# A change to a kernel

A Trainium2 kernel in raw Bass. Each change is traced through the code before it is run; then its result is given, and at the end why.

## The inputs

From the reference program:

~~~python
D_MODEL = 1024
BATCH = 1
SEQ = 256
DEPTH = 4
DEC_BATCH = 8
DEC_SEQ = 16
PAST_LEN = 128
CHUNK = 64
N_META = 16
N_MIXERS = 3
N_A = (DEPTH + N_MIXERS - 1) // N_MIXERS
N_B = (DEPTH + N_MIXERS - 2) // N_MIXERS
N_C = DEPTH // N_MIXERS
N_HEADS = 16
N_KV_HEADS = 4
HEAD_DIM = D_MODEL // N_HEADS
GROUP = N_HEADS // N_KV_HEADS
IDX_HEADS = 8
IDX_DIM = 64
TOP_K_MAX = 256
Q_BLOCK = 128
NEG_INF = -1e30
N_BUCKETS = 32
MAX_DISTANCE = 128
D_RNN = D_MODEL
LRU_BLOCKS = 4
LRU_BLOCK = D_RNN // LRU_BLOCKS
CONV_B = 4
LRU_C = 8.0
CONV_C = 3
D_FF = -(-8 * D_MODEL // (3 * 256)) * 256
RMS_EPS = 1e-6
kernel_name = "hybrid_dsa_rglru_shortconv_stream_step"
~~~

The reference program's inputs, by name, type and shape:

~~~text
x_prompt: float32 [1, 256, 1024]
x_sample: float32 [8, 16, 1024]
cache_k: float32 [2, 8, 128, 4, 64]
cache_v: float32 [2, 8, 128, 4, 64]
cache_kidx: float32 [2, 8, 128, 64]
state_h: float32 [1, 8, 1024]
state_conv_b: float32 [1, 8, 3, 1024]
state_conv_c: float32 [1, 8, 2, 1024]
meta_tokens: float32 [16, 1024]
rel_bias: float32 [32, 16]
norm_mix: float32 [4, 1024]
norm_ffn: float32 [4, 1024]
norm_final: float32 [1024]
a_wq: float32 [2, 1024, 1024]
a_wk: float32 [2, 1024, 256]
a_wv: float32 [2, 1024, 256]
a_wo: float32 [2, 1024, 1024]
a_wiq: float32 [2, 1024, 512]
a_wik: float32 [2, 1024, 64]
a_wiw: float32 [2, 1024, 8]
b_wy: float32 [1, 1024, 1024]
b_by: float32 [1, 1024]
b_wx: float32 [1, 1024, 1024]
b_bx: float32 [1, 1024]
b_conv_w: float32 [1, 4, 1024]
b_conv_b: float32 [1, 1024]
b_wr: float32 [1, 4, 256, 256]
b_br: float32 [1, 1024]
b_wi: float32 [1, 4, 256, 256]
b_bi: float32 [1, 1024]
b_lam: float32 [1, 1024]
b_wo: float32 [1, 1024, 1024]
b_bo: float32 [1, 1024]
c_win: float32 [1, 1024, 3072]
c_conv_w: float32 [1, 3, 1024]
c_wo: float32 [1, 1024, 1024]
f_wg: float32 [4, 1024, 2816]
f_wu: float32 [4, 1024, 2816]
f_wd: float32 [4, 2816, 1024]
~~~

## The kernel

This version passes the check below. Parts that the changes do not touch are left out, as marked.

~~~python
from contextlib import ExitStack
import numpy as np
import concourse.bass as bass
from concourse import mybir
F32 = mybir.dt.float32
F32R = mybir.dt.float32r
BF16 = mybir.dt.bfloat16
ALU = mybir.AluOpType
ACT = mybir.ActivationFunctionType
D = 1024
CH = D // 128
META, SEQ = 16, 256
NP_TOK = META + SEQ
NB, NQ, PAST = 8, 16, 128
# ... lines 15 to 20 left out
CHUNK = 64
EPS = 1e-6
KEYS_S = PAST + NQ
KEYS_A = META + 2 * CHUNK
KEYS_B = NP_TOK
TOPK_P, TOPK_S = 64, 36
ROUNDS_P = TOPK_P // 8
PAD_S = -TOPK_S % 8
# ... lines 29 to 46 left out
    return k, sum(1 for kd, _ in REC[:k] if kd != "g")
# ... lines 48 to 51 left out
C_ID, C_DUP, C_D16, C_BSEL = 0, 128, 256, 272
NCONST = 280
# ... lines 54 to 56 left out
    runs = []
# ... lines 58 to 66 left out
LAYER_OF_A = [0, 3]
# ... lines 68 to 70 left out
    for gp in range(2):
# ... lines 72 to 78 left out
GROUPS = [core_groups(a) for a in range(2)]
ITEMS = [[it for g in GROUPS[a] for it in g] for a in range(2)]
N_IT = [len(i) for i in ITEMS]
IB = [0, N_IT[0]]
GROUP_OF = [[g for g, its in enumerate(GROUPS[a]) for _ in its] for a in range(2)]
LAST = [[max(n for n, h in enumerate(GROUP_OF[a]) if h == g) for g in range(len(GROUPS[a]))] for a in range(2)]
GB = [0, len(GROUPS[0])]
PROMPT = [[n for n, it in enumerate(ITEMS[a]) if it[0] == "prompt"] for a in range(2)]
PB = [0, len(PROMPT[0])]
def buffer_of(a, g):
    return (g - len(GROUPS[a]) // 2 * GROUPS[a][g][0][1]) % 2
def turn_uses(a):
    at, k = [], 0
    for its in GROUPS[a]:
        kind, _, what = its[0]
        for s in range(len(its)):
            if kind == "meta" or (kind == "prompt" and what[0]):
                at.append((k, 0, True))
                k += 1
            else:
                at.append((k, s % 2, s % 2 == 1))
                k += s % 2
    return at, k
USE, N_USE = zip(*[turn_uses(a) for a in range(2)])
UB = [0, N_USE[0]]
# ... lines 104 to 112 stand in the diff
        for its in GROUPS[a]:
            kind, of, what = its[0]
            if of != gp:
                continue
            if kind == "prompt":
                og.append((k + what[0], what[2] == 2))
                k += 2 if what[0] and what[2] else 0
# ... lines 120 to 125 left out
LAG_NORM, LAG_TURN, LAG_COPY, LAG_PV, LAG_HI, LAG_LO = 1, 3, 4, 5, 6, 7
WO_TAIL = 9
Q_LATE = 8
def dense_steps(a):
    half = N_IT[a] // 2
# ... lines 131 to 141 left out
def program(nc, w_all, x_t, params, consts, rel_t, st_b, st_h, st_c, ck_t, cki_t, cv,
            y_t, k_t, v_t, ki_t, h_o, cb_o, cc_o):
    ctx = ExitStack()
    with ctx:
        cursor = [nc.sbuf_base if not callable(nc.sbuf_base) else nc.sbuf_base()]
        cursor[0] = (cursor[0] + 63) // 64 * 64
        def at(name, shape, dt, offset):
            return nc.alloc_sbuf_tensor_at(name, shape, dt, offset=offset)
# ... lines 150 to 152 left out
        def sb(name, shape, dt=F32):
            t = at(name, shape, dt, cursor[0])
            cursor[0] += size(shape, dt)
            return t
# ... lines 157 to 159 left out
            def sb(self, name, shape, dt=F32):
                t = at(name, shape, dt, self.at)
                self.at += size(shape, dt)
                assert self.at <= self.end, (name, self.at - self.end)
                return t
        def sem(name):
            return ctx.enter_context(nc.semaphore(name))
# ... lines 167 to 176 left out
        rsq = cursor[0]
        v_p = at("v_p", [128, 2, 12, 32], F32, rsq)
# ... lines 179 to 181 left out
        cst = sb("cst", [128, NCONST])
# ... lines 183 to 191 left out
        h0a = sb("h0a", [128, CH, NB])
        small = sb("small", [128, 12, CH])
        kiw = sb("kiw", [128, T])
# ... lines 195 to 201 stand in the diff
        rel_row = sb("rel_row", [16, RELW])
        rh = cursor[0]
        h_hi, h_lo = sb("h_hi", [128, FCH, T], F32R), sb("h_lo", [128, FCH, T], F32R)
# ... lines 205 to 211 stand in the diff
        kz = R.sb("kz", [128, 2, 2, NP_TOK])
        k_s = R.sb("k_s", [128, NB, 2, KEYS_S])
        v_tok = R.sb("v_tok", [128, 5, 256])
        v_c = R.sb("v_c", [128, NB, 256])
# ... lines 216 to 224 stand in the diff
        qi_t = R.sb("qi_t", [128, 4, SEQ])
        qi_blk = R.sb("qi_blk", [128, NB, 128])
        kiz = R.sb("kiz", [128, 2, NP_TOK])
        NR = 4
        relu_p = [R.sb(f"relu_p{n}", [128, 2 * KEYS_A]) for n in range(NR)]
        relu_s = [R.sb(f"relu_s{n}", [128, KEYS_S]) for n in range(2)]
        w_blk = R.sb("w_blk", [128, NB, 128])
        w_exp = R.sb("w_exp", [128, 128])
        half_b, pt_bytes = CH * T * 2, 3 * 512 * 4
        assert pt_bytes <= half_b
        full_b = size([128, CH, T], F32)
        pt = [[at("pt00", [128, 3, 512], F32, rb + half_b), at("pt01", [128, 3, 512], F32, rb + full_b + half_b)],
              [at("pt10", [128, 3, 512], F32, ra), at("pt11", [128, 3, 512], F32, ra + pt_bytes)]]
        R = Region(rtemp, 4 * T * 4)
        NL = 5
        lg = [R.sb(f"lg{n}", [128, NP_TOK]) for n in range(NL)]
        nmx = R.sb("nmx", [128, 8])
        esum = R.sb("esum", [128, 8])
        rinv = R.sb("rinv", [128, 8])
        squared = [gate_s, up_s, silu_s, hid_s, sqsum, sq, std, rstd]
        yg = at("yg", [128, CH, T], F32, ra)
        R = Region(rh, hbytes)
# ... lines 247 to 255 left out
        R = Region(rh, hbytes)
# ... lines 257 to 260 left out
        assert cursor[0] <= nc.sbuf_usable_end, cursor[0]
        bank = [ctx.enter_context(nc.psum_tensor(f"bank{n}", [128, 512], F32)) for n in range(8)]
# ... lines 263 to 266 left out
        unit_used = sem("unit_used")
# ... lines 268 to 272 left out
        ss_done = sem("ss_done")
        std_ready = sem("std_ready")
        rstd_ready = sem("rstd_ready")
        silu_ready = sem("silu_ready")
        hid_ready = sem("hid_ready")
        hid_hi = sem("hid_hi")
# ... lines 279 to 285 stand in the diff
        set_up = sem("set_up")
        consts_made = sem("consts_made")
        pool_set = sem("pool_set")
# ... lines 289 to 295 left out
        relu_done = sem("relu_done")
        summed = sem("summed")
        wsum_done = sem("wsum_done")
# ... lines 299 to 311 stand in the diff
        rows_set, tap_ready = sem("rows_set"), sem("tap_ready")
        xc_fed = sem("xc_fed")
        gate_out = sem("gate_out")
# ... lines 315 to 325 left out
        def width(item):
            kind, _, what = item
            return (KEYS_A, KEYS_B)[what[0]] if kind == "prompt" else KEYS_S if kind == "sample" else META
        def turned(item):
            kind, _, what = item
            if kind == "prompt":
                return [META, META + 128] if what[0] else [META]
            return [0]
        def dense_bank(a, k):
# ... lines 335 to 344 stand in the diff
            return CH * (n - 1) + m
        def out_bank(t0, m):
            return bank[4 + m] if m < 4 else bank[(t0 + 16 + m) % 4]
        def aff(i, k, c):
            return c if i is None else i * k + c
        C0 = [0, 0, 0, META]
# ... lines 351 to 368 left out
        def out_views(a, g, dst):
            kind, gp, what = GROUPS[a][g][0]
            ps = bank[6 + OUT[a][g][0] % 2]
            rows = [slice(0, 64), slice(64, 128)]
# ... lines 373 to 388 left out
        def _(sp):
            def load(i, u, k):
# ... lines 391 to 393 left out
                src = w_all[u] if i is None else w_all[bass.ds(i * k + u, 1)].rearrange("o p n -> (o p) n")
                sp.dma_start(raw[:, s, :], src).then_inc(raw_in[s], 16)
# ... lines 396 to 401 left out
            for dst, src in ((cst, consts), (stb, st_b), (sth, st_h), (stc, st_c)):
                sp.dma_start(dst[:], src).then_inc(in_small, 16)
# ... lines 404 to 411 left out
            def load_halves(w):
                for n in range(8):
# ... lines 414 to 416 left out
                    src = w_all[m:m + 2, :, c:c + 512].rearrange("o p n -> p o n")
                    sp.dma_start(raw[:, u % RING, :].rearrange("p (o n) -> p o n", o=2), src).then_inc(raw_in[u % RING], 16)
# ... lines 419 to 424 left out
            for m in (0, 4):
                sp.wait_ge(y_ready, m + 2)
                sp.dma_start(y_t[:, m:m + 2, :], yg[:, m:m + 2, META:T]).then_inc(y_out, 16)
            sp.wait_ge(y_out, 16 * 4)
        @block.gpsimd
        def _(pool):
            pool.memset(ones[:], 1.0).then_inc(pool_set, 1)
            pool.memset(eps_c[:], EPS).then_inc(pool_set, 1)
            def zeros_of_scores():
                for v in (w_blk, kiz, qi_blk):
                    pool.memset(v[:], 0.0).then_inc(zeroed, 1)
# ... lines 436 to 450 stand in the diff
                for pr in range(2):
                    pool.dma_start(bias_s[:, pr, :], bass.AP(scratch.tensor, offset=8 * pr * RELW + RELW - 1 - (REL - PAST) - (KEYS_S - 1),
                                   ap=[[RELW, 8], [1, NQ], [1, KEYS_S]])).then_inc(in_bias, 16)
                    pool.dma_start(bias_m[:, pr, :], bass.AP(scratch.tensor, offset=8 * pr * RELW + RELW - 1 - REL - (META - 1),
                                   ap=[[RELW, 8], [1, NQ], [1, META]])).then_inc(in_bias, 16)
                pool.dma_start(v_c[:], cv[a]).then_inc(in_bias, 16)
            def load_keys(a):
                pool.dma_start(ki_s[0:64, :, 0:PAST], cki_t[a]).then_inc(in_cache, 16)
                pool.dma_start(ki_s[64:128, :, 0:PAST], cki_t[a]).then_inc(in_cache, 16)
                for pr in range(2):
                    pool.dma_start(k_s[:, :, pr, 0:PAST], ck_t[a][:, pr]).then_inc(in_cache, 16)
            def squares(n, m, tile):
                if tile is not None:
                    pool.wait_ge(evacuated, tile + 1)
                if m == 0:
                    pool.wait_ge(ss_done, n)
# ... lines 467 to 472 left out
            def histories(rows, first, step_, width, n):
                v = rows[:, :, first - width:first]
                return bass.AP(v.tensor, offset=v.offset, ap=[list(v.ap[0]), list(v.ap[1]), [step_, n], [1, width]])
            def rows_of_core(a):
                pool.wait_ge(in_bias, 96 * (a + 1))
                pool.wait_ge(vt_done, a + 1)
                def biased(j):
                    _, gp, (t, gi, r) = ITEMS[a][PROMPT[a][j]]
                    keys = width(ITEMS[a][PROMPT[a][j]])
                    pool.wait_ge(masks, 3 * a + 1 + t)
                    if j >= 3:
# ... lines 484 to 498 stand in the diff
                pool.wait_ge(in_small, 64)
                pool.tensor_copy(xe[:, :, XC_P:XCW].rearrange("p c (b w) -> p c b w", b=NB)[:, :, :, 0:3], stb[:]).then_inc(rows_set, 1)
                pool.wait_ge(rows_set, 2)
# ... lines 502 to 525 left out
                for what in (restart, scale, merge):
                    for m in range(0 if what is merge else 4, CH):
                        what(m)
# ... lines 529 to 534 left out
            for v in few:
# ... lines 536 to 540 left out
            for c, n, b in runs:
                pool.tensor_copy(rel_row[:, RELW - c - n:RELW - c], rel_sb[:, b:b + 1].to_broadcast([16, n])).then_inc(pool_set, 1)
            pool.wait_ge(pool_set, 4 + len(runs))
            pool.dma_start(scratch, rel_row[:]).then_inc(rel_out, 16)
# ... lines 545 to 551 stand in the diff
                    if a:
                        pool.wait_ge(unit_used, UNIT0[l])
                        zeros_of_scores()
# ... lines 555 to 561 stand in the diff
                    for gi in range(2):
                        rows = slice(64 * gi, 64 * gi + 64)
                        pool.dma_start(k_t[a][rows, :, 0:NP_TOK], kz[rows, gi, :, :]).then_inc(out_sem, 16)
                    for pr in range(2):
# ... lines 566 to 572 stand in the diff
                if l == 2:
                    pool.wait_ge(conv_ready, 3 * CH)
                    pool.tensor_copy(hist_c[:], histories(ce, CC_P, CC_S, 2, 1 + NB)).then_inc(hist, 1)
                    pool.wait_ge(hist, 3)
# ... lines 577 to 584 left out
        def _(pe):
            def unit(i, u, k, blocks, rhs, c0, ps, first, last, fed_from=None, cols=128, done=True, half=None, after=None):
# ... lines 587 to 590 left out
                for n, (b, kc) in enumerate(blocks):
# ... lines 592 to 596 left out
                    mm = pe.matmul(out, wl, hi[:, kc, c0:T], start=False, stop=(last and n == len(blocks) - 1))
                    if done and n == len(blocks) - 1:
                        mm.then_inc(unit_used, 1)
                    elif half is not None and n == len(blocks) - 1:
                        mm.then_inc(half, 1)
# ... lines 602 to 607 left out
            def sum_squares(n):
# ... lines 609 to 612 left out
                pe.matmul(bank[4][:, 0:T], ones[:], sqsum[:], start=True, stop=True).then_inc(ss_done, 1)
# ... lines 614 to 636 left out
            def attention(l, a):
# ... lines 638 to 657 left out
                for n, c in enumerate((META, META + 128, S0)):
                    mm = pe.transpose(bank[5][:, 8 * n:8 * n + 8], kiw[64:72, c:c + 128], cst[64:72, C_ID + 64:C_ID + 72])
# ... lines 660 to 670 left out
                def score(k):
# ... lines 672 to 682 left out
                    elif k % 2 == 0 and k < 28:
# ... lines 684 to 688 left out
                        pe.matmul(ps[:, 0:KEYS_S], qi_blk[:, b, :], ki_s[:, b, :], start=True, stop=True).then_inc(sc_done, 1)
                    elif k % 2 and 15 <= k < 31:
# ... lines 691 to 694 left out
                        pe.matmul(bank[4][:, 0:KEYS_S], w_blk[:, b, :], relu_s[b % 2][:], start=(b == 0),
                                  stop=(b == NB - 1)).then_inc(wsum_done, 1)
                def values_by_token():
                    pe.wait_ge(evacuated, t0 + 9)
                    pe.wait_ge(relu_done, 20 * (a + 1))
                    pe.wait_ge(v_spread, 2 * (a + 1))
                    for n in range(5):
                        for ch in range(2):
                            col = 256 * (n % 2) + 128 * ch
                            if n < 2:
                                src = v_f[:, ch, META + 128 * n:META + 128 * n + 128]
                            else:
                                src = v_p[:, ch, 4 * (n - 2):4 * (n - 2) + 4, :].rearrange("p b k -> p (b k)")
                            mm = pe.transpose(bank[5 + n // 2][:, col:col + 128], src, ident)
                    mm.then_inc(vt_done, 1)
# ... lines 710 to 717 left out
                def dense(k, b):
# ... lines 719 to 735 left out
                    mm = pe.matmul(out, wl, hi[:, kc, c0:T], start=False, stop=(kc == ends[1]))
                    if b == 7:
                        mm.then_inc(unit_used, 1)
                    elif k >= 4 and b == 3:
                        mm.then_inc(half_done, 1)
                def logits(n):
                    kind, gp, what = ITEMS[a][n]
# ... lines 743 to 745 left out
                    else:
                        pe.wait_ge(lg_ready, IB[a] + n - 1)
                    ps = logit_bank(a, n)[:, 0:keys]
                    if kind == "prompt":
                        t, gi, r = what
                        pe.wait_ge(evacuated, t0 + 9 + 4 * gp + r + 1)
                        mm = pe.matmul(ps, q_t[:, 4 * gp + r, 128 * t:128 * t + 128], kz[:, gi, gp, 0:keys], start=True, stop=True)
                    elif kind == "sample":
                        b = what
                        pe.wait_ge(masks, 3 * a + 3)
                        pe.wait_ge(evacuated, t0 + 9 + 4 * gp + 4)
                        pe.matmul(ps, sel_b[:, b, :], mask[2][:, 0:KEYS_S], start=True, stop=False)
                        mm = pe.matmul(ps, q_blk[:, gp, b, :], k_s[:, b, gp, :], start=False, stop=True)
                    else:
                        for gi in range(2):
                            mm = pe.matmul(ps, q_blk[:, gp, NB, :], kz[:, gi, gp, 0:META], start=(gi == 0), stop=(gi == 1))
                    mm.then_inc(lg_done, 1)
                def turn(n):
                    k, h, ends = USE[a][n]
                    g, s = GROUP_OF[a][n], slot_of(a, n)
                    if h == 0:
                        if k >= 2:
                            pe.wait_ge(pt_copied, UB[a] + k - 1)
# ... lines 769 to 779 stand in the diff
                        mm = pe.transpose(ps[:, 256:384], few[f % 2][:], ident)
                    if ends:
                        mm.then_inc(tr_done, 1)
                def values(g):
                    kind, gp, what = GROUPS[a][g][0]
# ... lines 785 to 812 stand in the diff
                    mm.then_inc(pv_done, 1)
                for n in range(N_IT[a] + LAG_PV + 1):
                    if n < N_IT[a]:
                        logits(n)
                    for k, b in DENSE[a][n]:
                        dense(k, b)
                    if 0 <= n - LAG_TURN < N_IT[a]:
                        turn(n - LAG_TURN)
                    for g, e in enumerate(LAST[a]):
                        if e + LAG_PV == n:
                            values(g)
                pe.wait_ge(o_ready, OB[a] + N_OUT[a])
                pe.wait_ge(lg_ready, IB[a] + N_IT[a])
# ... lines 826 to 876 left out
            for c in range(3):
                for n, v in enumerate((sqsum, gate_s)):
                    mm = pe.matmul(bank[4][:, 8 * c:8 * c + 8], v[:, META + 128 * c:META + 128 * c + 128], ones[:, 0:8],
                                   start=(n == 0), stop=(n == 1))
            mm.then_inc(ss_done, 1)
# ... lines 882 to 884 left out
            pe.matmul(bank[5][:, 0:T - META], ones[:], up_s[:, 0:T - META], start=True, stop=True).then_inc(rows_out, 1)
        @block.scalar
        def _(act):
# ... lines 888 to 890 left out
            def split(i, k, u):
# ... lines 892 to 894 left out
                if u >= RING:
                    act.wait_ge(unit_used, aff(i, k, u - RING + 1))
# ... lines 897 to 906 left out
            def rms(n):
                if n == 0:
                    act.wait_ge(pool_set, 2)
                act.wait_ge(ss_done, n + 1)
                nc.scalar.activation(std[:], bank[4][:, 0:T], ACT.Sqrt, bias=eps_c[:], scale=1.0 / D).then_inc(std_ready, 1)
            def residual(l, u_end, tile, dst, g):
                table(ACT.Sqrt)
                for m in range(CH):
# ... lines 915 to 918 left out
                    elif g == P_NFIN:
                        act.wait_ge(evacuated, tile + m + 1)
                        nc.scalar.activation(yg[:, m, :], x[:, m, :], ACT.Copy, scale=par[:, g, m:m + 1]).then_inc(gained, 1)
# ... lines 922 to 929 left out
            def ffn(l):
# ... lines 931 to 934 left out
                with act.Fori(0, FCH // 2) as i:
                    for j in range(2):
# ... lines 937 to 941 left out
                        dst = h_hi[:, bass.ds(i * 2 + j, 1), c0:T].rearrange("p o t -> p (o t)")
                        nc.scalar.activation(dst, hid_s[:, c0:T], ACT.Copy).then_inc(hid_hi, 1)
# ... lines 944 to 946 left out
            def attention(l, a):
# ... lines 948 to 952 left out
                def relu(r):
                    act.wait_ge(sc_done, 20 * a + r + 1)
                    src = bank[6 + r % 2]
                    if r < 12:
# ... lines 957 to 960 left out
                        dst = relu_p[s % NR][:, 0:keys]
                    else:
                        b = 8 * a + r - 12
                        if b >= 2:
                            act.wait_ge(wsum_done, b - 1)
                        keys = KEYS_S
                        dst = relu_s[b % 2][:]
                    nc.scalar.activation(dst, src[:, 0:keys], ACT.Relu).then_inc(relu_done, 1)
# ... lines 969 to 977 left out
                def exp(n):
                    keys = width(ITEMS[a][n])
                    act.wait_ge(lg_ready, IB[a] + n + 1)
                    b8 = n % 8
                    nc.scalar.activation(lg[n % NL][:, 0:keys], lg[n % NL][:, 0:keys], ACT.Exp, bias=nmx[:, b8:b8 + 1],
                                         scale=-1.0, accum_out=esum[:, b8:b8 + 1]).then_inc(ex_done, 1)
                def copies(n):
                    k = USE[a][n][0]
                    kind, gp, what = ITEMS[a][n]
                    g, s = GROUP_OF[a][n], slot_of(a, n)
                    p, ps = pt[gp][buffer_of(a, g)], bank[4 + k % 2]
# ... lines 989 to 1004 stand in the diff
                    act.wait_ge(pv_done, GB[a] + g + 1)
                    if g < 2:
                        act.wait_ge(out_sem, 16 * OUTS[l])
                    for src, dst in out_views(a, g, b_hi):
                        ins = nc.scalar.activation(dst, src, ACT.Copy)
                    ins.then_inc(o_hi, 1)
                start = [step_of(a, k, 0) for k in range(8)]
                for n in range(N_IT[a] + LAG_HI):
                    if 0 <= n - LAG_COPY < N_IT[a] and USE[a][n - LAG_COPY][2]:
                        copies(n - LAG_COPY)
                    for g, e in enumerate(LAST[a]):
                        if e + LAG_HI == n and OUT[a][g][1]:
                            high(g)
                    if n < N_IT[a]:
# ... lines 1019 to 1023 left out
            def recurrent(l):
# ... lines 1025 to 1033 left out
                def high(m):
                    act.wait_ge(conv_ready, m + 1)
                    nc.scalar.activation(b_hi[:, m, :], xc[:, m, :], ACT.Copy).then_inc(conv_hi, 1)
                def gate(w):
                    act.wait_ge(unit_used, u0 + rec_unit("g", w)[0] + 1)
# ... lines 1039 to 1057 left out
                def merged_high(m):
                    act.wait_ge(yh_ready, m + 1)
                    nc.scalar.activation(b_hi[:, m, :], y_b[:, m, :], ACT.Copy).then_inc(hy_hi, 1)
# ... lines 1061 to 1077 left out
            def conv(l):
                u0, t0 = UNIT0[l], TILE0[l]
                rms(2 * l)
                for m in range(CH):
# ... lines 1082 to 1084 left out
                    nc.scalar.activation(b_hi[:, m, :], hid_s[:], ACT.Copy).then_inc(conv_hi, 1)
# ... lines 1086 to 1112 left out
        def _(dve):
# ... lines 1114 to 1134 left out
            def scaled(dst, ps, c0=0, rows=128, src=None):
                src = ps[0:rows, 0:T - c0] if src is None else src
# ... lines 1137 to 1186 left out
            def attention(l, a):
                u0, t0 = UNIT0[l], TILE0[l]
                c0 = C0[l]
                rows = [slice(0, 64), slice(64, 128)]
# ... lines 1191 to 1200 left out
                def indexer_q(j):
                    ps = tile(1 + j)
                    if j == 0:
                        dve.wait_ge(zeroed, ZEROED * a + 3)
                    nc.vector.tensor_tensor(qi_t[:, j, :], ps[:, META:S0], rstd[:, META:S0], ALU.mult)
                    for par_, p in enumerate(rows):
                        c = 64 * par_ + NQ * j
                        ins = nc.vector.tensor_tensor(qi_blk[p, :, c:c + NQ], streams(ps[p, S0:T]), streams(rstd[p, S0:T]), ALU.mult)
                    ins.then_inc(evacuated, 1)
# ... lines 1210 to 1212 left out
                for par_, p in enumerate(rows):
                    ins = nc.vector.tensor_copy(kiz[p, par_, :], bank[4][p, 0:NP_TOK])
                ins.then_inc(aux_ready, 1)
                for par_ in range(2):
                    ins = nc.vector.tensor_tensor(
# ... lines 1218 to 1220 left out
                ins.then_inc(aux_ready, 1)
                nc.vector.tensor_copy(ki_s[:, :, PAST:KEYS_S], streams(bank[4][:, S0:T])).then_inc(step, 1)
# ... lines 1223 to 1227 left out
                diag = bass.AP(w_blk[:].tensor, offset=w_blk[:].offset, ap=[list(w_blk[:].ap[0]), [128 + NQ, NB], [1, NQ]])
# ... lines 1229 to 1234 left out
                def sums(r):
# ... lines 1236 to 1240 left out
                    for n, h in enumerate(heads):
                        src = relu_p[s % NR][:, keys * n:keys * n + keys]
                        if h == 0:
                            ins = nc.vector.tensor_scalar(w, src, w_tok[:, t, 0:1], None, ALU.mult)
                        else:
                            ins = nc.vector.scalar_tensor_tensor(out=w, in0=src, scalar=w_tok[:, t, h:h + 1], in1=w,
# ... lines 1247 to 1249 left out
                    ins.then_inc(summed, 1)
# ... lines 1251 to 1257 left out
                def mask_made(t):
                    nc.vector.tensor_scalar(mask[t][:], work[t][:], TAKEN, MASKED, ALU.not_equal, ALU.mult).then_inc(masks, 1)
                def keys_out(k):
                    ps = done(5 + k)
                    if k == 0:
                        dve.wait_ge(zeroed, ZEROED * a + 4)
                    if k < 2:
                        for gi, p in enumerate(rows):
                            nc.vector.tensor_tensor(kz[p, gi, k, :], ps[p, 0:S0], rstd[p, 0:S0], ALU.mult)
                        nc.vector.tensor_tensor(k_s[:, :, k, PAST:KEYS_S], streams(ps[:, S0:T]), streams(rstd[:, S0:T]),
# ... lines 1268 to 1270 left out
                def queries(dst, src, r):
                    return nc.vector.scalar_tensor_tensor(out=dst, in0=src, scalar=HD ** -0.5, in1=r, op0=ALU.mult, op1=ALU.mult)
                def queries_out(m, ps):
                    if m == 0:
                        dve.wait_ge(zeroed, ZEROED * a + 5)
                    gp, r = m // 4, m % 4
                    queries(q_t[:, m, :], ps[:, META - c0:S0 - c0], rstd[:, META:S0])
                    for gi, p in enumerate(rows):
                        c = 64 * gi + NQ * r
                        if not c0:
                            queries(q_blk[p, gp, NB, c:c + NQ], ps[p, 0:META], rstd[p, 0:META])
                        ins = queries(q_blk[p, gp, 0:NB, c:c + NQ], streams(ps[p, S0 - c0:T - c0]), streams(rstd[p, S0:T]))
                    ins.then_inc(evacuated, 1)
                def values_out():
                    dve.wait_ge(vt_done, a + 1)
                    nc.vector.tensor_copy(v_tok[:, 0:2, :].rearrange("p t c -> p (t c)"), bank[5][:])
# ... lines 1287 to 1293 stand in the diff
                                          .to_broadcast([128, 2, 4, META])).then_inc(v_spread, 1)
                split(None, 0, u0 + 5 + AHEAD)
                for r in range(8):
# ... lines 1297 to 1305 left out
                for _ in range(2):
# ... lines 1307 to 1309 left out
                for _ in range(4):
# ... lines 1311 to 1319 left out
                for _ in range(3):
# ... lines 1321 to 1323 left out
                for _ in range(2):
                    take(1)
                dve.wait_ge(wsum_done, NB * (a + 1))
                chain(nc.vector.memset(work[2][:, KEYS_S:KEYS_S + PAD_S], DUMMY))
                nc.vector.tensor_copy(work[2][:, 0:KEYS_S], bank[4][:, 0:KEYS_S]).then_inc(scores_copied, 1)
# ... lines 1329 to 1331 left out
                queries_out(2, done(11))
                for _ in range(2):
                    take(1)
# ... lines 1335 to 1347 stand in the diff
                        dve.wait_ge(biased_ready, PB[a] + j + 1)
                        bias = bm[j % 3][:, 0:keys]
                    elif kind == "sample":
                        bias = backwards(bias_s[:, gp, :])
                    else:
# ... lines 1353 to 1384 stand in the diff
                        ins = nc.vector.tensor_tensor(dst, src, hi.bitcast(F32), ALU.subtract)
                    ins.then_inc(o_ready, 1)
                def half_out(m):
                    if m % 2:
                        dve.wait_ge(unit_used, u0 + 17 + m // 2 + 1)
                    else:
                        dve.wait_ge(half_done, 4 * a + m // 2 + 1)
                    xm = x[:, m, c0:T]
                    nc.vector.tensor_tensor(xm, dense_bank(a, 4 + m)[:, 0:T - c0], xm, ALU.add).then_inc(evacuated, 1)
# ... lines 1394 to 1410 stand in the diff
                        if ends[k] + 1 == n:
                            if k < 4:
                                dve.wait_ge(unit_used, u0 + 13 + k + 1)
# ... lines 1414 to 1416 left out
                    for g, e in enumerate(LAST[a]):
                        if e + LAG_LO == n < N_IT[a] + LAG_LO - 1 and OUT[a][g][1]:
                            low(g)
                    for k in range(8):
                        if start[k] + 1 == n:
                            split(None, 0, u0 + 13 + k + AHEAD)
                    if n == 2:
                        take(1)
                    if n == 3:
                        mask_made(1)
                    if n in (4, 6, 8, 10, 12):
                        take(2)
# ... lines 1429 to 1432 left out
            def recurrent(l):
                u0, t0 = UNIT0[l], TILE0[l]
                rows = lambda v: v.rearrange("p (b w) -> p b w", b=NB)
                def copy_out(k, kind, m):
                    if kind == "g":
                        return
                    dve.wait_ge(unit_used, u0 + k + 1)
# ... lines 1440 to 1446 left out
                def taps(m):
# ... lines 1448 to 1456 left out
                    nc.vector.scalar_tensor_tensor(out=rows(xc[:, m, S0:T]), in0=rows(xe[:, m, XC_P:XCW])[:, :, 3:XC_S], scalar=cw(3),
                                                   in1=rows(cv[:, XC_P:XCW])[:, :, 0:NQ], op0=ALU.mult, op1=ALU.add).then_inc(conv_ready, 1)
# ... lines 1459 to 1498 left out
            def conv(l):
# ... lines 1500 to 1502 left out
                rows = lambda v: v.rearrange("p (b w) -> p b w", b=NB)
# ... lines 1504 to 1649 left out
    ins = {
        "w_all": _units(a),
        "x_t": _chunks(tokens).transpose(0, 2, 1),
        "params": _chunks(params),
        "consts": consts,
        "rel_t": a["rel_bias"].T,
# ... lines 1656 to 1662 left out
    ins = {k: np.ascontiguousarray(v) for k, v in ins.items()}
# ... lines 1664 to 1685 left out
~~~

## The check

Each version is built for the chip and then run in the instruction-level simulator with its race detector on. The run must end, and the outputs must be finite and agree with the reference within bounds. A version can fail by a data race, a semaphore race, a deadlock, NaN or inf, wrong values, a read of memory that it has not written, or a refusal by the build. The simulator fills memory that was never written with NaN and refuses most reads of bytes that still belong to an earlier tile. The race detector takes semaphore waits and drains, with what follows from them, as order. Queue order serves between TensorE's matmuls and transposes, except in the row-tile case below; on another engine it does not order a compute instruction's write after an earlier compute instruction's read, whatever the distance. It also counts as data races, when nothing orders them, two engines on one PSUM bank and 32-partition quadrant, reads included; two matmuls from different row tiles of one tiling mode into one bank and quadrant; and two Pool instructions in which different Q7 cores both read or both write the same 16 partitions, the cores being counted from each operand's start partition. A wait on an engine's compute instruction covers its earlier compute instructions. Most reads of SBUF or PSUM bytes last written under another tensor's name are refused, padding included.

## Change 1, to the kernel above

~~~diff
--- before.py
+++ after.py
@@ -104,9 +104,13 @@
 def slot_of(a, n):
     g = GROUP_OF[a][n]
     return n - (LAST[a][g] - len(GROUPS[a][g]) + 1)
-SLOT_COL = (0, 256, 128, 384)
+def fours(a, g):
+    return sum(len(its) == 4 for its in GROUPS[a][:g])
 def fourth(a, k):
     return [g for g, its in enumerate(GROUPS[a]) if len(its) == 4][k]
+FB = [0, fours(0, len(GROUPS[0]))]
+SLOT_COL = (0, 256, 128, 384)
+KR = META
 def out_groups(a):
     og, k = [], 0
     for gp in range(2):
@@ -195,7 +199,6 @@
         mask = [sb("mask_a", [128, KEYS_A], BF16), sb("mask_b", [128, KEYS_B], BF16),
                 sb("mask_s", [128, KEYS_S + PAD_S], BF16)]
         fin = sb("fin", [128, 8])
-        few = [sb(f"few{n}", [128, 128]) for n in range(2)]
         top8 = sb("top8", [128, 3, 8])
         w_tok = sb("w_tok", [128, 3, IH])
         rel_sb = sb("rel_sb", [16, 32])
@@ -205,7 +208,7 @@
         hbytes = cursor[0] - rh
         ident = cst[:, C_ID:C_ID + 128]
         bm = [at("bm0", [128, NP_TOK], F32, rsq), at("bm1", [128, NP_TOK], F32, rsq + 1088), sb("bm2", [128, NP_TOK])]
-        diag = [at(f"diag{n}", [128, 128], F32, rsq + 2176 + 512 * n) for n in range(4)]
+        few = [sb(f"few{n}", [128, 128]) for n in range(2)]
         R = Region(rh, hbytes)
         q_t = R.sb("q_t", [128, CH, SEQ])
         q_blk = R.sb("q_blk", [128, 2, NB + 1, 128])
@@ -216,9 +219,7 @@
         bias_p = R.sb("bias_p", [128, HEADS, NP_TOK])
         bias_s = R.sb("bias_s", [128, 2, KEYS_S])
         bias_m = R.sb("bias_m", [128, 2, META])
-        rk = R.at
         ki_s = R.sb("ki_s", [128, NB, KEYS_S])
-        few_t = [at(f"few_t{n}", [128, 512], F32, rk + 2048 * n) for n in range(2)]
         work = [R.sb("work_a", [128, KEYS_A]), R.sb("work_b", [128, KEYS_B]), R.sb("work_s", [128, KEYS_S + PAD_S])]
         R = Region(rb, buf_bytes)
         v_f = R.sb("v_f", [128, 2, T])
@@ -279,7 +280,7 @@
         in_x = [sem(f"in_x{n}") for n in range(CH // 2)]
         in_par, in_small, in_rel, in_cache = sem("in_par"), sem("in_small"), sem("in_rel"), sem("in_cache")
         in_bias = sem("in_bias")
-        zeroed, ZEROED = sem("zeroed"), 7 + NL
+        zeroed, ZEROED = sem("zeroed"), 5 + NL
         scores_copied = sem("scores_copied")
         half_done = sem("half_done")
         first_done = sem("first_done")
@@ -299,13 +300,11 @@
         masks = sem("masks")
         vt_done, vt_ready = sem("vt_done"), sem("vt_ready")
         lg_done, lg_ready = sem("lg_done"), sem("lg_ready")
-        ex_done, diag_ready = sem("ex_done"), sem("diag_ready")
-        rinv_ready, biased_ready = sem("rinv_ready"), sem("biased_ready")
+        ex_done, pn_ready, biased_ready = sem("ex_done"), sem("pn_ready"), sem("biased_ready")
         tr_done = sem("tr_done")
         pt_copied = sem("pt_copied")
         pv_done = sem("pv_done")
-        few_ready, few_copied = sem("few_ready"), sem("few_copied")
-        v_spread = sem("v_spread")
+        few_ready, v_spread, rinv_ready = sem("few_ready"), sem("v_spread"), sem("rinv_ready")
         o_hi, o_ready = sem("o_hi"), sem("o_ready")
         conv_ready, conv_hi = sem("conv_ready"), sem("conv_hi")
         gelu_ready, xb_ready = sem("gelu_ready"), sem("xb_ready")
@@ -335,10 +334,12 @@
             return bank[(TILE0[LAYER_OF_A[a]] + 13 + k % 2) % 4]
         def logit_bank(a, n):
             return bank[(TILE0[LAYER_OF_A[a]] + 15 + n % 2) % 4]
-        GROUPS4 = [sum(len(its) == 4 for its in GROUPS[a]) for a in range(2)]
-        FB = [0, GROUPS4[0]]
-        def fours(a, g):
-            return sum(len(its) == 4 for its in GROUPS[a][:g])
+        def few_upto(a, n):
+            return 4 * FB[a] + sum(ITEMS[a][i][0] != "meta" for i in range(n + 1))
+        def few_turned(a, g):
+            kind, gp, what = GROUPS[a][g][0]
+            t = pt[gp][buffer_of(a, g)]
+            return t[:, 2, 384:512] if kind == "prompt" and what[0] else t[:, 1, 128:256]
         def uses_upto(a, g):
             return UB[a] + USE[a][LAST[a][g]][0] + 1
         def acc_count(n, m):
@@ -436,15 +437,6 @@
             def zeros_of_core():
                 for v in (kz[:], q_blk[:]):
                     pool.memset(v, 0.0).then_inc(zeroed, 1)
-            def zeros_of_rows(a):
-                for v in lg:
-                    pool.memset(v[:], 0.0).then_inc(zeroed, 1)
-                pool.wait_ge(ss_done, 2 * LAYER_OF_A[a] + 1)
-                pool.memset(v_p[:], 0.0).then_inc(zeroed, 1)
-            def zeros_of_turned(a):
-                pool.wait_ge(wsum_done, NB * (a + 1))
-                pool.memset(few_t[0][:], 0.0)
-                pool.memset(few_t[1][:], 0.0).then_inc(zeroed, 1)
             def load_core(a):
                 pool.dma_start(bias_p[:], bass.AP(scratch.tensor, offset=RELW - 1 - (REL - META - 128) - (NP_TOK - 1),
                                                   ap=[[1, 128], [RELW, HEADS], [1, NP_TOK]])).then_inc(in_bias, 16)
@@ -484,15 +476,23 @@
                         pool.wait_ge(lg_ready, IB[a] + PROMPT[a][j - 3] + 1)
                     pool.tensor_tensor(bm[j % 3][:, 0:keys], backwards(bias_p[:, 4 * (2 * gp + gi) + r, 0:keys]), mask[t][:, 0:keys],
                                        ALU.add).then_inc(biased_ready, 1)
+                def few_keys(n):
+                    kind, gp, _ = ITEMS[a][n]
+                    if kind == "meta":
+                        return
+                    f, s = fours(a, GROUP_OF[a][n]), slot_of(a, n)
+                    if f >= 2:
+                        pool.wait_ge(tr_done, UB[a] + USE[a][LAST[a][fourth(a, f - 2)]][0] + 1)
+                    pool.wait_ge(rinv_ready, IB[a] + n + 1)
+                    c = 0 if kind == "prompt" else PAST
+                    pool.tensor_scalar(few[f % 2][:, 32 * s:32 * s + 16], lg[n % NL][:, c:c + 16], rinv[:, n % 8:n % 8 + 1], None,
+                                       ALU.mult).then_inc(few_ready, 1)
                 j = 0
                 for n in range(N_IT[a]):
                     while j < len(PROMPT[a]) and PROMPT[a][j] <= n + 2:
                         biased(j)
                         j += 1
-                    pool.wait_ge(rinv_ready, IB[a] + n + 1)
-                    if n >= 4:
-                        pool.wait_ge(tr_done, UB[a] + USE[a][n - 4][0] + 1)
-                    pool.tensor_scalar(diag[n % 4][:], ident, rinv[:, n % 8:n % 8 + 1], None, ALU.mult).then_inc(diag_ready, 1)
+                    few_keys(n)
             def recurrent(l):
                 pool.wait_ge(unit_used, UNIT0[l])
                 pool.memset(xe[:, :, 0:3], 0.0).then_inc(rows_set, 1)
@@ -545,7 +545,8 @@
             pool.wait_ge(rel_out, 16)
             load_core(0)
             pool.wait_ge(ss_done, 1)
-            zeros_of_rows(0)
+            for v in lg:
+                pool.memset(v[:], 0.0).then_inc(zeroed, 1)
             for l in range(DEPTH):
                 if l in LAYER_OF_A:
                     a = LAYER_OF_A.index(l)
@@ -555,7 +556,8 @@
                         load_keys(a)
                         zeros_of_core()
                         load_core(a)
-                        zeros_of_rows(a)
+                        for v in lg:
+                            pool.memset(v[:], 0.0).then_inc(zeroed, 1)
                     pool.wait_ge(aux_ready, 3 * a + 1)
                     pool.dma_start(ki_t[a], kiw[0:64, :]).then_inc(out_sem, 16)
                     pool.wait_ge(evacuated, TILE0[l] + 9)
@@ -566,7 +568,6 @@
                         pool.dma_start(k_t[a][:, pr, NP_TOK:T].rearrange("p (b q) -> p b q", b=NB),
                                        k_s[:, :, pr, PAST:KEYS_S]).then_inc(out_sem, 16)
                     pool.dma_start(v_t[a], v_f[:]).then_inc(out_sem, 16)
-                    zeros_of_turned(a)
                     rows_of_core(a)
                 if l == 1:
                     recurrent(l)
@@ -769,11 +770,10 @@
                         else:
                             pe.wait_ge(scores_copied, a + 1)
                             pe.wait_ge(vt_ready, a + 1)
-                    pe.wait_ge(diag_ready, IB[a] + n + 1)
+                    pe.wait_ge(pn_ready, IB[a] + n + 1)
                     ps = bank[4 + k % 2]
                     for i, c in enumerate(turned(ITEMS[a][n])):
-                        mm = pe.matmul(ps[:, 128 * (h + i):128 * (h + i) + 128], lg[n % NL][:, c:c + 128], diag[n % 4][:],
-                                       start=True, stop=True)
+                        mm = pe.transpose(ps[:, 128 * (h + i):128 * (h + i) + 128], lg[n % NL][:, c:c + 128], ident)
                     if s == 3:
                         f = fours(a, g)
                         pe.wait_ge(few_ready, 4 * FB[a] + 4 * f + 4)
@@ -785,28 +785,32 @@
                     p = pt[gp][buffer_of(a, g)]
                     og, ends = OUT[a][g]
                     pe.wait_ge(pt_copied, uses_upto(a, g))
-                    if len(GROUPS[a][g]) == 4:
-                        pe.wait_ge(few_copied, FB[a] + fours(a, g) + 1)
                     if og >= 2:
                         pe.wait_ge(o_ready, OB[a] + og - 1)
                     ps = bank[6 + og % 2]
                     if kind == "prompt":
-                        tiles = [0, 1, 2] if what[0] else [0, 2]
                         col = 128 * what[2]
-                        for i in tiles:
+                        for i in range(2 if what[0] else 1):
                             for gi in range(2):
                                 v = 64 * (2 * gp + gi)
-                                src = p[:, i, 256 * gi:256 * gi + 256] if i < 2 else few_t[g % 2][:, 256 * gi:256 * gi + 256]
-                                mm = pe.matmul(ps[64 * gi:64 * gi + 64, col:col + 256], v_tok[:, i, v:v + 64], src,
-                                               start=(i == 0), stop=(i == 2))
+                                pe.matmul(ps[64 * gi:64 * gi + 64, col:col + 256], v_tok[:, i, v:v + 64],
+                                          p[:, i, 256 * gi:256 * gi + 256], start=(i == 0), stop=False)
+                        for s in range(4):
+                            gi, c = s % 2, col + 128 * (s // 2)
+                            v = 64 * (2 * gp + gi)
+                            rows = slice(32 * s, 32 * s + KR)
+                            mm = pe.matmul(ps[64 * gi:64 * gi + 64, c:c + 128], v_tok[rows, 2, v:v + 64], few_turned(a, g)[rows, :],
+                                           start=False, stop=True)
                     elif kind == "sample":
                         pe.wait_ge(in_bias, 96 * (a + 1))
                         for n, (_, _, b) in enumerate(GROUPS[a][g]):
                             cols = slice(SLOT_COL[n], SLOT_COL[n] + 128)
-                            v = slice(128 * gp, 128 * gp + 128)
-                            if n == 0:
-                                pe.matmul(ps[:], v_tok[:, 3 + b // 4, v], few_t[g % 2][:], start=True, stop=False)
-                            mm = pe.matmul(ps[:, cols], v_c[:, b, v], p[:, 0, cols], start=False, stop=(n == 3))
+                            pe.matmul(ps[:, cols], v_c[:, b, 128 * gp:128 * gp + 128], p[:, 0, cols], start=True, stop=False)
+                        for n, (_, _, b) in enumerate(GROUPS[a][g]):
+                            cols = slice(SLOT_COL[n], SLOT_COL[n] + 128)
+                            rows = slice(32 * n, 32 * n + KR)
+                            mm = pe.matmul(ps[:, cols], v_tok[rows, 3 + b // 4, 128 * gp:128 * gp + 128], few_turned(a, g)[rows, :],
+                                           start=False, stop=True)
                     else:
                         mm = pe.matmul(ps[:, 0:128], v_tok[0:META, 2, 128 * gp:128 * gp + 128], p[0:META, 0, 0:128],
                                        start=True, stop=True)
@@ -989,16 +993,15 @@
                     act.wait_ge(tr_done, UB[a] + k + 1)
                     if g >= 2:
                         act.wait_ge(pv_done, GB[a] + g - 1)
+                    if gp and buffer_of(a, g):
+                        act.wait_ge(unit_used, u0 + 17)
+                    tiles = 3 if s == 3 else 2
+                    src = ps[:, 0:128 * tiles].rearrange("p (i q) -> p i q", i=tiles)
                     if kind == "prompt" and what[0]:
-                        tiles = 3 if s == 3 else 2
-                        c = SLOT_COL[s]
-                        nc.scalar.activation(p[:, 0:tiles, c:c + 128], ps[:, 0:128 * tiles].rearrange("p (i q) -> p i q", i=tiles),
-                                             ACT.Copy).then_inc(pt_copied, 1)
+                        nc.scalar.activation(p[:, 0:tiles, SLOT_COL[s]:SLOT_COL[s] + 128], src, ACT.Copy).then_inc(pt_copied, 1)
                     elif kind != "meta":
-                        tiles = 3 if s == 3 else 2
-                        dst = p[:, 0:2, :].rearrange("p i (c q) -> p (i c) q", q=256)[:, 0:tiles, 128 * (s // 2):128 * (s // 2) + 128]
-                        nc.scalar.activation(dst, ps[:, 0:128 * tiles].rearrange("p (i q) -> p i q", i=tiles),
-                                             ACT.Copy).then_inc(pt_copied, 1)
+                        halves = p[:, 0:2, :].rearrange("p i (c q) -> p (i c) q", q=256)
+                        nc.scalar.activation(halves[:, 0:tiles, 128 * (s // 2):128 * (s // 2) + 128], src, ACT.Copy).then_inc(pt_copied, 1)
                     else:
                         nc.scalar.activation(p[0:META, 0, 0:128], ps[0:META, 0:128], ACT.Copy).then_inc(pt_copied, 1)
                 def high(g):
@@ -1287,7 +1290,6 @@
                     nc.vector.tensor_copy(v_tok[:, 2:4, :].rearrange("p t c -> p (t c)"), bank[6][:])
                     nc.vector.tensor_copy(v_tok[:, 4, :], bank[7][:, 0:256]).then_inc(vt_ready, 1)
                 def spread():
-                    dve.wait_ge(zeroed, ZEROED * a + 6 + NL)
                     dve.wait_ge(evacuated, t0 + 9)
                     nc.vector.tensor_copy(v_p[:, :, 4:12, 0:NQ], v_f[:, :, S0:T].rearrange("p c (b q) -> p c b q", b=NB)).then_inc(v_spread, 1)
                     nc.vector.tensor_copy(v_p[:, :, 0:4, 0:META], v_f[:, :, 0:META].rearrange("p c (o q) -> p c o q", o=1)
@@ -1335,13 +1337,14 @@
                 queries_out(3, done(12))
                 dve.wait_ge(scores_copied, a + 1)
                 dve.wait_ge(in_bias, 96 * (a + 1))
-                dve.wait_ge(zeroed, ZEROED * a + 6 + NL)
+                dve.wait_ge(zeroed, ZEROED * (a + 1))
                 def reduced(n):
                     kind, gp, what = ITEMS[a][n]
                     keys = width(ITEMS[a][n])
                     dve.wait_ge(lg_done, IB[a] + n + 1)
                     if n >= NL:
                         dve.wait_ge(tr_done, UB[a] + USE[a][n - NL][0] + 1)
+                        dve.wait_ge(few_ready, few_upto(a, n - NL))
                     if kind == "prompt":
                         t, gi, r = what
                         j = PROMPT[a].index(n)
@@ -1353,32 +1356,14 @@
                         bias = backwards(bias_m[:, gp, :])
                     nc.vector.tensor_tensor_reduce(lg[n % NL][:, 0:keys], logit_bank(a, n)[:, 0:keys], bias, -1.0, 3.0e38,
                                                    ALU.add, ALU.min, nmx[:, n % 8:n % 8 + 1]).then_inc(lg_ready, 1)
-                def inverse(n):
+                def normalise(n):
+                    kind, gp, what = ITEMS[a][n]
                     dve.wait_ge(ex_done, IB[a] + n + 1)
-                    nc.vector.reciprocal(rinv[:, n % 8:n % 8 + 1], esum[:, n % 8:n % 8 + 1]).then_inc(rinv_ready, 1)
-                def few_keys(n):
-                    kind, gp, _ = ITEMS[a][n]
-                    if kind == "meta":
-                        return
-                    f, s = fours(a, GROUP_OF[a][n]), slot_of(a, n)
-                    if f >= 2:
-                        dve.wait_ge(tr_done, UB[a] + USE[a][LAST[a][fourth(a, f - 2)]][0] + 1)
+                    b8 = n % 8
+                    nc.vector.reciprocal(rinv[:, b8:b8 + 1], esum[:, b8:b8 + 1]).then_inc(rinv_ready, 1)
                     dve.wait_ge(rinv_ready, IB[a] + n + 1)
-                    c = 0 if kind == "prompt" else PAST
-                    nc.vector.tensor_scalar(few[f % 2][:, 32 * s:32 * s + 16], lg[n % NL][:, c:c + 16], rinv[:, n % 8:n % 8 + 1], None,
-                                            ALU.mult).then_inc(few_ready, 1)
-                def few_out(g):
-                    kind, gp, what = GROUPS[a][g][0]
-                    p = pt[gp][buffer_of(a, g)]
-                    turned = p[:, 2, 384:512] if kind == "prompt" and what[0] else p[:, 1, 128:256]
-                    dve.wait_ge(pt_copied, uses_upto(a, g))
-                    if g >= 2:
-                        dve.wait_ge(pv_done, GB[a] + g - 1)
-                    dve.wait_ge(zeroed, ZEROED * (a + 1))
-                    for s in range(4):
-                        at_s = slice(32 * s, 32 * s + 32)
-                        ins = nc.vector.tensor_copy(few_t[g % 2][at_s, SLOT_COL[s]:SLOT_COL[s] + 128], turned[at_s, :])
-                    ins.then_inc(few_copied, 1)
+                    row = lg[n % NL][:, META:width(ITEMS[a][n])] if kind == "prompt" else lg[n % NL][:, 0:PAST]
+                    nc.vector.tensor_scalar(row, row, rinv[:, b8:b8 + 1], None, ALU.mult).then_inc(pn_ready, 1)
                 def low(g):
                     dve.wait_ge(o_hi, OB[a] + OUT[a][g][0] + 1)
                     for (src, dst), (_, hi) in zip(out_views(a, g, b_lo), out_views(a, g, b_hi)):
@@ -1394,17 +1379,12 @@
                 start = [step_of(a, k, 0) for k in range(8)]
                 ends = [step_of(a, k, 7) for k in range(4)] + [step_of(a, 4 + m // 2, 4 * (m % 2) + 3) for m in range(8)]
                 for n in range(N_IT[a] + LAG_LO):
-                    for g, e in enumerate(LAST[a]):
-                        if e + LAG_PV == n and len(GROUPS[a][g]) == 4:
-                            few_out(g)
                     if n < N_IT[a]:
                         reduced(n)
-                    if 0 <= n - 2 < N_IT[a]:
-                        few_keys(n - 2)
                     if n == 0:
                         split(None, 0, u0 + 12 + AHEAD)
                     if 0 <= n - LAG_NORM < N_IT[a]:
-                        inverse(n - LAG_NORM)
+                        normalise(n - LAG_NORM)
                     if n == N_IT[a] + LAG_LO - 1:
                         low(len(LAST[a]) - 1)
                     for k in range(12):
~~~

### Trace

1. Hunks in order.
- Helpers: `fours`, `FB`, `SLOT_COL` move; `KR = META` = 16 is new.
- `few` moves behind `bm2`; `diag` and `few_t` go.
- `ZEROED` goes from 7+NL to 5+NL (12 to 10). `diag_ready` and `few_copied` go; `pn_ready` comes.
- `few_upto` and `few_turned` are new.
- Pool: `zeros_of_rows` (with the `v_p` memset and its `ss_done` wait) and `zeros_of_turned` go; the `lg` memsets stay inline. `few_keys` moves to Pool.
- PE `turn`: a transpose by `ident` replaces the product with `diag`. PE `values`: the few keys become K=16 matmuls at rows 32s.
- ACT `copies`: new wait `unit_used >= u0+17`.
- DVE: `spread` loses its `zeroed` wait; `reduced` gains `few_ready`; `normalise` replaces `inverse`; `few_out` goes.

2. The `zeroed` count. Remaining increments per layer are 3 (`w_blk`, `kiz`, `qi_blk`), 2 (`kz`, `q_blk`) and 5 (`lg`), so 10. The DVE waits for `ZEROED * (a + 1)`, 10 then 20. The count closes. It also shows that no `v_p` memset remains under `zeroed`. `pool_set >= 4 + len(runs)` is met by `ones`, `eps_c`, two for `few`, and the runs, so none hides there.

3. Who writes `v_p` now? Its shape is [128, 2, 12, 32]. `spread` writes `v_p[:, :, 4:12, 0:NQ]` and `v_p[:, :, 0:4, 0:META]`, with NQ = META = 16. All 12 blocks get columns 0..15; columns 16..31 get nothing.
The unchanged reader is `src = v_p[:, ch, 4 * (n - 2):4 * (n - 2) + 4, :].rearrange("p b k -> p (b k)")`, passed to `pe.transpose`. For n=2, ch=0 it reads blocks 0..3, 128 columns, of which 64 are unwritten under this name. The same holds for n=3 and n=4.

4. Do those bytes have another owner? `v_p` lies at `rsq`, 2*12*32*4 = 3072 bytes of space shared with `bm0` (rsq) and `bm1` (rsq+1088). The removed memset waited for `ss_done`, which points to the square-sum buffers lying there; their allocation lines are left out. Either the gaps were last written under such a name, or they were never written. In layer 3, Pool's biased rows `bm0` and `bm1` of layer 0 have also been there. The check refuses most reads of either kind, padding included. That `values` later uses only rows 32s..32s+15 does not change that the transpose itself reads the gaps. Followed to a failure: it comes in layer 0, before any `values`.

5. The `few` tiles: `for v in few` on Pool is kept and their own space is only reordered. `few_keys` writes columns 32s..32s+15 and the transpose reads 128, all written under `few`. Reuse at f>=2 waits for `tr_done` of group f-2. Closes.

6. Normalising. Prompt: DVE scales columns META..keys while Pool reads 0..15. Sample: DVE scales 0..127 and Pool reads 128..143. These are disjoint. Prompt transposes start at 16 and 144 for 272 keys, or at 16 for 144 keys, so all lie in normalised columns. PE waits `pn_ready >= IB+n+1`, one increment per item. `rinv_ready` is one per item as well. Slot reuse of `lg` at n>=5 waits for both PE and Pool; `few_upto` skips meta items exactly as `few_keys` does. `rinv[n % 8]` is rewritten after that same Pool wait. Closes.

7. Matmul over `few_turned`, prompt: s=0 reads rows 0..15 and writes partitions 0..63 at column c; s=2 reads rows 64..79 and writes the same partitions at c+128. They share bank 6+og%2 and quadrants 0 and 1, come from different row tiles, and have no wait between them. s=1 and s=3 do likewise in quadrants 2 and 3. For sample groups n=0..3 use rows 0, 32, 64, 96 and write all 128 partitions of one bank. The check counts this as a data race, and the Trainium skill's PSUM page says such writes raise a collision. This is a second fault, met later.

8. Accumulation bits in the sample branch. The first loop does four `start=True` matmuls on columns 0, 256, 128, 384 of one bank. The PSUM page says a `first_mm` clears the bits of the whole 2 KiB bank over the written quadrants. After n=3 only columns 384..511 have bits set. The second loop's `start=False` writes for n=0,1,2 then overwrite, dropping the cache part of the values. On a chip that gives wrong values. In the prompt branch gi=0 and gi=1 write different quadrants, and all tiles of one group finish before the next start, so that branch is sound.

9. `turned` for copies: with s==3 the third 128 columns land at tile 2, columns 384..511 for what[0], or at `p[:, 1, 128:256]` otherwise (block index 2 of the (i c) split, offset 128). `few_turned` names the same places. Closes.

10. The new ACT wait `unit_used >= u0+17` needs dense k=0..3 to finish. The step table `dense_steps` is left out, so whether it can cycle is not decided here.

11. Does `spread` without `zeroed` race on `v_p`? It waits `evacuated >= t0+9`, whose producers use `rstd`, derived after `ss_done`. The square sums are thus consumed. Pool writes `bm` only after `vt_done`. No race shows there.

12. Weighing. Three faults stand: the transpose of unwritten gaps in `v_p` (certain on every schedule, in `values_by_token`), row tiles sharing a bank and quadrant, and cleared bits in sample groups. The first is met before any `values` call, so the forecast is a refused read, with the row-tile race as next most likely.

Verdict before the run: it reads memory that it has not written, or goes out of bounds (chance of passing: 3 in 100).

### Result

The version failed with a data race.

~~~text
PsumBankConflict: PSUM bank conflict (core 0): PE WRITE(bank6) and the earlier PE WRITE(bank6) both use PSUM bank 6, partitions 0-31, and nothing orders them: the earlier instruction is PE instruction #426 and engine PE is only synchronized with PE instructions through #413. PSUM collision: two Tensor Engine matmuls from different row tiles (stationary operands at SBUF partitions 0 and 64, tiling mode 32x64) write the same PSUM bank quadrant (partitions 0-63 and 0-63) without ordering. The PE array runs different row tiles of one tiling mode concurrently; on trn2 this is NRT error 1004 (PSUM_COLLISION) at 4 or more fp32 columns per matmul and silently wrong sums at 1-2 columns.
Prior Instruction I-1911 :  PE Matmult out=[dt.float32@bank6_set:[[512, 64], [1, 128]]] in=[dt.float32@pt00_122_set+640:[[1536, 16], [1, 128]], dt.float32@v_tok_101_set+512:[[1280, 16], [1, 64]]] start_tensor_calc=False stop_tensor_calc=True tile_size=(32, 64) tile_position=(0, 0) 
Current Instruction I-1913 :  PE Matmult out=[dt.float32@bank6_set+128:[[512, 64], [1, 128]]] in=[dt.float32@pt00_122_set+98944:[[1536, 16], [1, 128]], dt.float32@v_tok_101_set+82432:[[1280, 16], [1, 64]]] start_tensor_calc=False stop_tensor_calc=True tile_size=(32, 64) tile_position=(64, 0) 
~~~

## Trying a fix

Step 7 found it: I-1911 and I-1913 are the `s == 0` and `s == 2` products, row tiles 0 and 64 in bank6. This repair makes each wait for the last, across groups too. The slips of steps 3 and 8 are mended as well.

~~~diff
--- before.py
+++ after.py
@@ -281,5 +281,5 @@
         in_par, in_small, in_rel, in_cache = sem("in_par"), sem("in_small"), sem("in_rel"), sem("in_cache")
         in_bias = sem("in_bias")
-        zeroed, ZEROED = sem("zeroed"), 5 + NL
+        zeroed, ZEROED = sem("zeroed"), 6 + NL
         scores_copied = sem("scores_copied")
         half_done = sem("half_done")
@@ -306,4 +306,5 @@
         pv_done = sem("pv_done")
         few_ready, v_spread, rinv_ready = sem("few_ready"), sem("v_spread"), sem("rinv_ready")
+        few_added = sem("few_added")
         o_hi, o_ready = sem("o_hi"), sem("o_ready")
         conv_ready, conv_hi = sem("conv_ready"), sem("conv_hi")
@@ -546,5 +547,5 @@
             load_core(0)
             pool.wait_ge(ss_done, 1)
-            for v in lg:
+            for v in lg + [v_p]:
                 pool.memset(v[:], 0.0).then_inc(zeroed, 1)
             for l in range(DEPTH):
@@ -559,4 +560,6 @@
                         for v in lg:
                             pool.memset(v[:], 0.0).then_inc(zeroed, 1)
+                        pool.wait_ge(ss_done, 2 * l + 1)
+                        pool.memset(v_p[:], 0.0).then_inc(zeroed, 1)
                     pool.wait_ge(aux_ready, 3 * a + 1)
                     pool.dma_start(ki_t[a], kiw[0:64, :]).then_inc(out_sem, 16)
@@ -786,4 +789,7 @@
                     og, ends = OUT[a][g]
                     pe.wait_ge(pt_copied, uses_upto(a, g))
+                    if g:
+                        pe.wait_ge(pv_done, GB[a] + g)
+                    added = 3 * (FB[a] + fours(a, g))
                     if og >= 2:
                         pe.wait_ge(o_ready, OB[a] + og - 1)
@@ -800,16 +806,24 @@
                             v = 64 * (2 * gp + gi)
                             rows = slice(32 * s, 32 * s + KR)
+                            if s:
+                                pe.wait_ge(few_added, added + s)
                             mm = pe.matmul(ps[64 * gi:64 * gi + 64, c:c + 128], v_tok[rows, 2, v:v + 64], few_turned(a, g)[rows, :],
                                            start=False, stop=True)
+                            if s < 3:
+                                mm.then_inc(few_added, 1)
                     elif kind == "sample":
                         pe.wait_ge(in_bias, 96 * (a + 1))
                         for n, (_, _, b) in enumerate(GROUPS[a][g]):
                             cols = slice(SLOT_COL[n], SLOT_COL[n] + 128)
-                            pe.matmul(ps[:, cols], v_c[:, b, 128 * gp:128 * gp + 128], p[:, 0, cols], start=True, stop=False)
+                            pe.matmul(ps[:, cols], v_c[:, b, 128 * gp:128 * gp + 128], p[:, 0, cols], start=(n == 0), stop=False)
                         for n, (_, _, b) in enumerate(GROUPS[a][g]):
                             cols = slice(SLOT_COL[n], SLOT_COL[n] + 128)
                             rows = slice(32 * n, 32 * n + KR)
+                            if n:
+                                pe.wait_ge(few_added, added + n)
                             mm = pe.matmul(ps[:, cols], v_tok[rows, 3 + b // 4, 128 * gp:128 * gp + 128], few_turned(a, g)[rows, :],
                                            start=False, stop=True)
+                            if n < 3:
+                                mm.then_inc(few_added, 1)
                     else:
                         mm = pe.matmul(ps[:, 0:128], v_tok[0:META, 2, 128 * gp:128 * gp + 128], p[0:META, 0, 0:128],
@@ -1291,4 +1305,5 @@
                     nc.vector.tensor_copy(v_tok[:, 4, :], bank[7][:, 0:256]).then_inc(vt_ready, 1)
                 def spread():
+                    dve.wait_ge(zeroed, ZEROED * (a + 1))
                     dve.wait_ge(evacuated, t0 + 9)
                     nc.vector.tensor_copy(v_p[:, :, 4:12, 0:NQ], v_f[:, :, S0:T].rearrange("p c (b q) -> p c b q", b=NB)).then_inc(v_spread, 1)
~~~

Every 16-row product now waits for the completion of the one before, through `few_added` inside a group and `pv_done` between groups, three plus one increments each. Only the first sample product clears bits, and `v_p` is zeroed under a count of 11 per layer. The waits on `few_added` and `pv_done` name earlier instructions of one queue, so they close no cycle. The remaining risks are the semaphore total, a miscount, and a race elsewhere that the first message hid, such as around `few` or the new ACT wait. Chance of passing: 73 in 100.

The patched version stopped with an error in the simulator.

~~~text
RuntimeError: I-1918: start=False matmul into bank6 outside an open accumulation group in that PSUM bank (none started, already stopped, or the data belongs to another group): missing start=True?
~~~

### A second try, on top of the first

The first fault is gone: no race is reported, and another one that it hid now shows. In the prompt branch the `i == 0` product opens one group of 256 columns per `gi`. Change 1 ends each 16-row product with `stop=True`, so `s == 0` closes the group of quadrants 0 and 1 while `s == 2`, in the same quadrants at `col + 128`, still has to add to it. Counted on from I-1913, with the added instructions, I-1918 is that `s == 2` product. Only `s == 2` and `s == 3` may stop. The sample branch has the same slip: `n == 0` stops a bank that `n == 1` to `n == 3` still use, and its one start names only 128 columns. Each stream there needs its own start, cache product and 16-row product, finished before the next start.

~~~diff
--- before.py
+++ after.py
@@ -809,5 +809,5 @@
                                 pe.wait_ge(few_added, added + s)
                             mm = pe.matmul(ps[64 * gi:64 * gi + 64, c:c + 128], v_tok[rows, 2, v:v + 64], few_turned(a, g)[rows, :],
-                                           start=False, stop=True)
+                                           start=False, stop=(s >= 2))
                             if s < 3:
                                 mm.then_inc(few_added, 1)
@@ -816,10 +816,8 @@
                         for n, (_, _, b) in enumerate(GROUPS[a][g]):
                             cols = slice(SLOT_COL[n], SLOT_COL[n] + 128)
-                            pe.matmul(ps[:, cols], v_c[:, b, 128 * gp:128 * gp + 128], p[:, 0, cols], start=(n == 0), stop=False)
-                        for n, (_, _, b) in enumerate(GROUPS[a][g]):
-                            cols = slice(SLOT_COL[n], SLOT_COL[n] + 128)
                             rows = slice(32 * n, 32 * n + KR)
                             if n:
                                 pe.wait_ge(few_added, added + n)
+                            pe.matmul(ps[:, cols], v_c[:, b, 128 * gp:128 * gp + 128], p[:, 0, cols], start=True, stop=False)
                             mm = pe.matmul(ps[:, cols], v_tok[rows, 3 + b // 4, 128 * gp:128 * gp + 128], few_turned(a, g)[rows, :],
                                            start=False, stop=True)
~~~

Each prompt group stays open in its two quadrants until its last 16-row product. Each sample stream opens, adds to and closes its own columns; the next start clears only bits of finished sums, not their data. The wait now stands before the cache product too, and the counts are unchanged. What may still fail is a later fault that this stop hid, in the buffers, the new ACT wait or layer 3, none of which the run has shown to be sound. Chance of passing: 77 in 100.

The patched version passed the check.

The patched version passed, so the row-tile race and the early stop are cured; it was not run on a chip. It adds more order than needed: prompt `s == 1` and `s == 3` write other quadrants than the product they wait for, and the patch gives up that overlap. Nor must each product wait for the last "across groups too": two groups that write different banks, by `ps = bank[6 + og % 2]`, need no `pv_done` wait between them. "Each stream there needs its own start" is false by the PSUM page: one start on the first product would serve, since the other columns' bits are then clear and their first products overwrite. No run shows that the `v_p` memset was needed.

## Why change 1 failed

The rule that decides the race is in the first message and on the Trainium skill's PSUM page: two row tiles of one tiling mode may not write one bank and quadrant unordered, and disjoint columns do not help. Before the change, every product that added few keys to a sum took all 128 rows, against the block-spread `few_t`.

The second fault has another rule. In the simulator, `stop=True` ends the accumulation group here, and in the same bank and quadrants a later `start=False` product of this kernel with no new start before it is refused, even at columns that the stopping product did not name. Before the change the stop stood only on the last product over those columns. The PSUM page says that on the chip `last_mm` behaves as no flag, so this refusal is not a chip fault. In the prompt branch the second try therefore changes nothing that a chip would meet; it only satisfies the simulator.

Of the race a chip would be harmed: at 128 fp32 columns the page measures error 1004. This kernel on a chip: not run.

The trace in hindsight. Step 7 holds and decides the first result, but step 12 ranked it behind step 3, whose refusal it called "certain on every schedule". That took the transpose's read of the gaps for a refused one, though the check refuses only most such reads. Step 2 assigned two `pool_set` increments to `few`, though the body of `for v in few:` is left out. Step 5 did so too with "all written under `few`". Step 4 should have left open whether that read is refused, while step 7 rested wholly on printed lines.

The first run reported a conflict in `values`, which PE issues after the transposes of `values_by_token`, and no refused read of `v_p`. So the forecast of step 4, "it comes in layer 0, before any `values`", was not borne out. Both tries put the memset back all the same.

Step 8 called the prompt branch sound after looking only at starts. It did not look at the stops: `s == 0` closed what `s == 2` still added to. Its finding on the sample branch, four starts in one bank before the additions, is sound by the PSUM page but no run reached it. The patched version completes each stream's sum before the next start.

To carry over. When a full-height matmul is cut into slices at partitions 0, 32, 64 and 96, check whether two slices write one PSUM bank and quadrant with nothing that orders them, even at disjoint columns. For the simulator, check also that no slice there carries the stop while a later one still adds to the group. Rank a fault proved by printed lines and a stated rule above one that needs the absence of a write in lines left out, or the refusal of a read that the check may let pass.
